# A change to a kernel

A Trainium2 kernel in Tile for eight cores. Each change is traced through the code before it is run; then its result is given, and at the end why.

## The inputs

From the reference program:

~~~python
D_MODEL = 2048
BATCH = 1
SEQ = 256
DEPTH = 2
N_A_LAYERS = DEPTH // 2
N_B_LAYERS = DEPTH - N_A_LAYERS
CONV_WIDTH = 31
N_HEADS = 16
HEAD_DIM = D_MODEL // N_HEADS
D_FF = -(-(8 * D_MODEL) // (3 * 256)) * 256
BRANCHES = ((128, 1), (512, 4), (2048, 16))
BLOCK = 128
RMS_EPS = 1e-6
LN_EPS = 1e-5
kernel_name = "yoco_conformer_dilated_alibi"
_drawn_inputs = setup_float32
def setup_float32(seed: int = 0) -> dict:
    key = jax.random.key(0)
    ks = jax.random.split(key, 24)
    D, F, W = D_MODEL, D_FF, CONV_WIDTH
    def dense(k, shape, fan_in):
        return jax.random.normal(k, shape, jnp.float32) * (fan_in ** -0.5)
    def gain(k, shape):
        return 1.0 + 0.02 * jax.random.normal(k, shape, jnp.float32)
    def bias(k, shape):
        return 0.02 * jax.random.normal(k, shape, jnp.float32)
    return {
        "x": jax.random.normal(ks[0], (BATCH, SEQ, D), jnp.float32),
        "a_norm_g": gain(ks[1], (N_A_LAYERS, D)),
        "conv_w1": dense(ks[2], (N_A_LAYERS, D, 2 * D), D),
        "conv_b1": bias(ks[3], (N_A_LAYERS, 2 * D)),
        "conv_dw": dense(ks[4], (N_A_LAYERS, W, D), W),
        "conv_dw_b": bias(ks[5], (N_A_LAYERS, D)),
        "conv_ln_g": gain(ks[6], (N_A_LAYERS, D)),
        "conv_ln_b": bias(ks[7], (N_A_LAYERS, D)),
        "conv_w2": dense(ks[8], (N_A_LAYERS, D, D), D),
        "conv_b2": bias(ks[9], (N_A_LAYERS, D)),
        "kv_norm_g": gain(ks[10], (D,)),
        "w_k": dense(ks[11], (D, D), D),
        "w_v": dense(ks[12], (D, D), D),
        "b_norm_g": gain(ks[13], (N_B_LAYERS, D)),
        "w_q": dense(ks[14], (N_B_LAYERS, D, D), D),
        "w_o": dense(ks[15], (N_B_LAYERS, D, D), D),
        "ffn_norm_g": gain(ks[16], (DEPTH, D)),
        "ffn_w_gate": dense(ks[17], (DEPTH, D, F), D),
        "ffn_w_up": dense(ks[18], (DEPTH, D, F), D),
        "ffn_w_down": dense(ks[19], (DEPTH, F, D), F),
        "final_norm_g": gain(ks[20], (D,)),
    }
def setup_float32(seed=0):
    import zlib
    import numpy as np
    out = dict(_drawn_inputs(seed))
    spreads = {}
    factors = {'a_norm_g': 3.868,
     'conv_b1': 3.753,
     'conv_ln_g': 3.528,
     'conv_ln_b': 4.124,
     'kv_norm_g': 7.289,
     'b_norm_g': 8.0,
     'ffn_norm_g': 3.105,
     'final_norm_g': 2.864}
    for name, (base, spread) in spreads.items():
        noise = np.random.default_rng([zlib.crc32(name.encode()), seed]).standard_normal(out[name].shape)
        drawn = base * np.exp(spread * noise) if base else spread * noise
        out[name] = __import__('jax').numpy.asarray(drawn.astype(out[name].dtype))
    for name, factor in factors.items():
        out[name] = (out[name] * factor).astype(out[name].dtype)
    return out
def setup_inputs():
    return {k: jnp.asarray(v).astype(jnp.bfloat16) for k, v in setup_float32(0).items()}
~~~

## The kernel

This version passes the check below. Parts that the changes do not touch are left out, as marked.

~~~python
import numpy as np
from concourse import mybir
import concourse.bass as bass
BF = mybir.dt.bfloat16
F16 = mybir.dt.float16
F32 = mybir.dt.float32
A = mybir.ActivationFunctionType
OP = mybir.AluOpType
AX = mybir.AxisListType
ET = mybir.EngineType
NC = 8
D = 2048
FF = 704
W = 31
WPS = (27, 25)
P = 128
CORES = ("core_a", "core_b", "hbm")
def input_shard_spec():
    last3 = (None, None, CORES)
    return {
        "conv_dw": last3,
        "conv_dw_b": (None, CORES),
# ... lines 23 to 35 left out
def _bias_table():
    q = np.arange(128, 256)[:, None]
    k = np.arange(256)[None, :]
    d = q - k
    mult = ((d <= 128).astype(np.float64) + (d % 4 == 0) + (d % 16 == 0)) * (d >= 0)
    lnm = np.log(np.maximum(mult, 1.0))
    out = np.zeros((8, 128, 2, 256), np.float32)
    for h in range(16):
        slope = 2.0 ** (-8.0 * (h + 1) / 16)
        out[h // 2, :, h % 2, :] = np.where(mult > 0, lnm - slope * d, -1e30)
    return out.reshape(8 * 128, 512)
def kernel(tc, ins, outs):
    nc = tc.nc
    V, S, T, G, SY = nc.vector, nc.scalar, nc.tensor, nc.gpsimd, nc.sync
# ... lines 50 to 65 left out
    with tc.sbuf_pool(name="sb", bufs=1) as pool, tc.psum_pool(name="ps", bufs=8) as pp:
        def sb(shape, dt, name, tag=None, bufs=None):
            kw = {}
            if tag:
                kw["tag"] = tag
            if bufs:
                kw["bufs"] = bufs
            return pool.tile(shape, dt, name=name, **kw)
        def bank(dt=F32):
            return pp.tile([P, 512] if dt == F32 else [P, 1024], dt, name="bank", tag="bank")
        def per_t(shape, dt, name):
            return [sb(shape, dt, f"{name}{t}") for t in range(2)]
# ... lines 78 to 91 left out
        with tc.collective(replica_groups=[list(range(8))], shared_outs=shared, sems=32) as cc, \
                tc.manual_schedule(engines={ET.PE, ET.DVE, ET.Activation, ET.Pool, ET.SP}):
            sem_i = [0]
            def send(dst, src, **pat):
                s = cc.sems[sem_i[0]]
                sem_i[0] += 1
                inc = cc.remote_dma_broadcast_einops(dst, src, remote_sem=s, **pat)
                cc.wait_inc(s, inc, acquire=[dst])
            wq_hist = []
            hold = [None]
            def after(ins_, other, why):
                tc.add_manual_dep(ins_, other.name,
                                  mybir.DependencyInfo(mybir.DependencyClass.Sync, mybir.DependencyReason.DATA),
                                  reason=why)
            deep = [3]
            rec = {}
            def wload(out, in_):
                depth = deep[0]
                ins_ = SY.dma_start(out=out, in_=in_).ins
                if hold[0] is not None:
                    after(ins_, hold[0], "leave the rings to the exchanges")
                    hold[0] = None
                if len(wq_hist) >= depth:
                    after(ins_, wq_hist[-depth], "keep the DMA rings shallow")
                wq_hist.append(ins_)
            warm = sb([P, 1], F32, "warm")
            V.memset(warm[:], 0.0)
            def table(func):
                S.activation(out=warm[:], in_=warm[:], func=func)
            x_sb = [sb([P, D], BF, f"x{t}", tag=f"xs{t}") for t in range(2)]
            k16 = sb([P, 496], F16, "k16")
            VR = [sb([P, P], BF, f"VR{i}") for i in range(5)]
            rows = {}
            pos = [0, 0, 0, 0, 0]
            def vload(eng, name, ap, n, which=0):
                rows[name] = (which, pos[which])
                eng.dma_start(out=VR[which][pos[which]:pos[which] + n, :], in_=ap)
                pos[which] += n
# ... lines 130 to 141 left out
            def late_loads():
                vload(G, "bg", ins["b_norm_g"].rearrange("o (k p) -> (o k) p", p=P), 16, 3)
                vload(G, "kvg", ins["kv_norm_g"].rearrange("(k p) -> k p", p=P), 16, 3)
            w1v = ins["conv_w1"][0].rearrange("(k p) f -> p k f", p=P)
            w1 = []
            def load_x(t):
                for hf in range(2):
                    (S if (t, hf) == (0, 1) else SY).dma_start(out=x_sb[t][:, 1024 * hf:1024 * hf + 1024],
                                 in_=ins["x"][0, t * P:(t + 1) * P, 1024 * hf:1024 * hf + 1024])
# ... lines 151 to 164 left out
            for c in range(2):
# ... lines 166 to 168 left out
                w2.append(w)
            def load_gu(l, g, depth, part=None):
                gv = ins["ffn_w_gate"][l].rearrange("(k p) f -> p k f", p=P)
                uv = ins["ffn_w_up"][l].rearrange("(k p) f -> p k f", p=P)
                c0, n, kk = ((0, 256, 4), (256, 448, 2))[g]
                deep[0] = depth
                halves = [sb([P, 8, 2 * n], BF, f"gu{l}_{g}{c}", tag=f"gu{g}{c}") for c in range(2)]
                todo = [(c, d, h) for c in range(2) for d in range(0, 8, kk) for h in range(2)]
                def some(m):
                    for c, d, h in todo[:m]:
                        ks = slice(8 * c + d, 8 * c + d + kk)
                        wload(halves[c][:, d:d + kk, h * n:(h + 1) * n], (gv, uv)[h][:, ks, c0:c0 + n])
                    del todo[:m]
                if part is None:
                    some(len(todo))
                    return halves
                some(part)
                return halves, some
            gu0a, more0 = load_gu(0, 0, 4, 4)
            gu = [gu0a, None]
            dn5 = sb([P, D], BF, "dn5")
# ... lines 190 to 194 left out
                def some(m):
                    for hf, k in todo[:m]:
                        lo = 64 if k == 5 else 0
                        r_ = k * P if k < 5 else FF - P
                        wload(w[k][lo:P, 1024 * hf:1024 * hf + 1024],
                              ins["ffn_w_down"][l, r_ + lo:r_ + P, 1024 * hf:1024 * hf + 1024])
                    del todo[:m]
# ... lines 202 to 215 left out
            def small(name, n=1):
                return sb([P, n], F32, name, tag=f"sm_{name}", bufs=2)
            def work(name, dt=F32, n=256, bufs=2):
                return sb([P, n], dt, name, tag=f"wk_{name}", bufs=bufs)
            def rsqrt(dst, src):
                n = src.shape[0]
                G.tensor_tensor(out=dst, in0=src, in1=mhalf[0:n, :], op=OP.pow)
            identb = sb([P, P], BF, "identb")
            V.tensor_copy(identb[:], ident16)
            VT = [None] * 5
            def vtrans(i):
                n = pos[i]
                vb = bank(BF)
                T.transpose(vb[:, 0:n], VR[i][0:n, :], identb[0:n, 0:n])
                VT[i] = sb([P, n], F32, f"VT{i}")
                V.tensor_copy(VT[i][:], vb[:, 0:n])
            def vec(name, i=0, n=1):
                w_, r_ = rows[name]
                return VT[w_][:, r_ + i:r_ + i + n]
# ... lines 235 to 242 left out
            def x_trans_pe(t, k0, k1):
                tb = bank(BF)
                for k in range(k1 - k0):
                    T.transpose(tb[:, k * P:(k + 1) * P], x_sb[t][:, (k0 + k) * P:(k0 + k + 1) * P], identb[:])
                return tb
            def x_trans(t, k0, k1, eng):
                x_trans_ev(t, k0, k1, eng, x_trans_pe(t, k0, k1))
            def x_trans_ev(t, k0, k1, eng, tb):
                n = k1 - k0
                if eng is V:
                    V.tensor_tensor(out=xgT[:, k0:k1, t * P:(t + 1) * P],
                                    in0=tb[:, 0:n * P].rearrange("p (k n) -> p k n", k=n),
                                    in1=vec("ag", k0, n).unsqueeze(2).to_broadcast([P, n, P]), op=OP.mult)
                else:
                    for k in range(n):
                        S.activation(out=xgT[:, k0 + k, t * P:(t + 1) * P], in_=tb[:, k * P:(k + 1) * P],
                                     func=A.Copy, scale=vec("ag", k0 + k))
            def warm_up(n):
                wz = bank()
                for i in range(n):
                    T.matmul(wz[:, 0:P], lhsT=oneb[:], rhs=oneb[:], start=True, stop=True)
            def x_sq(t):
                for hf in range(2):
                    S.activation(out=r7[t][:, 1024 * hf:1024 * hf + 1024].bitcast(BF), in_=x_sb[t][:, 1024 * hf:1024 * hf + 1024],
                                 func=A.Square, scale=float(D) ** -0.5, accum_out=ssx[t][:, hf:hf + 1])
            def x_ms(t):
                ms = small("ms")
                V.tensor_scalar(out=ms[:], in0=ssx[t][:, 0:1], scalar1=ssx[t][:, 1:2], scalar2=1e-6, op0=OP.add, op1=OP.add)
                dgx[t] = small("rs")
                rsqrt(dgx[t][:], ms[:])
            def x_dg(t):
                dg = work("dg", F16, P)
                V.tensor_scalar(out=dg[:], in0=ident16, scalar1=dgx[t][:], scalar2=None, op0=OP.mult)
                dgx[t] = dg
            def x_own(t):
                G.tensor_copy(xo[:, t, :], x_sb[t][:, bass.ds(pidg * 256, 256)])
            def x_rB(t):
                ps = bank()
                T.matmul(ps[:, 0:P], lhsT=oneb[:], rhs=dgx[t][:], start=True, stop=True)
                rB = sb([P, P], F32, "rB", tag="rB", bufs=2)
                S.activation(out=rB[:], in_=ps[:, 0:P], func=A.Copy)
                rBx[t] = rB
            def taps(eng, lst):
                for c, i in lst:
                    if eng is S:
                        S.activation(out=diag[:, c, i, :], in_=identb[:], func=A.Copy, scale=vec("dw", 2 * i + c))
                    else:
                        eng.tensor_scalar(out=diag[:, c, i, :], in0=identb[:], scalar1=vec("dw", 2 * i + c), scalar2=None, op0=OP.mult)
# ... lines 291 to 321 left out
            def conv_mm(t, cs=(0, 1)):
                if cs[0] == 0:
                    cps[t] = bank()
                    T.matmul(cps[t][:, 0:256], lhsT=oneb[0:1, :], rhs=dwb[:], start=True, stop=False, skip_group_check=True)
                pc = cps[t]
                n = WPS[t]
                for c in cs:
                    for i in range(n):
                        T.matmul(pc[:, c * P:(c + 1) * P], lhsT=ucv[:, c, t * P + i:t * P + i + P], rhs=diag[:, c, i, :],
                                 start=False, stop=False, skip_group_check=True)
            cv = {}
            def conv_dve(t, taps_):
                WP = WPS[t]
# ... lines 335 to 348 left out
            def conv_join(t):
                for c in range(2):
                    T.matmul(cps[t][:, c * P:(c + 1) * P], lhsT=cv["fin", t][:, c * P:(c + 1) * P], rhs=ident16,
                             start=False, stop=True, skip_group_check=True)
            def conv_stats(t):
                pc = cps[t]
                bs = sb([P, 6], F32, "bs", tag="bs", bufs=2)
                V.bn_stats(out=bs[:], in_=pc[:, 0:256])
                mv = small("mv", 2)
                V.bn_aggr(out=mv[:], in_=bs[:])
                mvi = V.scalar_tensor_tensor(out=mv[:, 1:2], in0=mv[:, 0:1], scalar=mv[:, 0:1], in1=mv[:, 1:2], op0=OP.mult, op1=OP.add)
                rec['mv', t] = mvi.ins
                send(r0[t][:], mv[:], repeat="R p f -> S p R f")
# ... lines 362 to 378 left out
            def ln_mm(t):
                zc, dl = lnp[t]
                tb = bank()
                for c in range(2):
                    T.matmul(tb[:, c * P:(c + 1) * P], lhsT=zc[:, c * P:(c + 1) * P], rhs=dl[:], start=True, stop=True)
                lnp[t] = tb
            def ln_b(t):
                tb = lnp[t]
                zs = work("zs", F16)
                for c in range(2):
                    rec['zs', t] = S.activation(out=zs[:, c * P:(c + 1) * P], in_=tb[:, c * P:(c + 1) * P], func=A.Silu,
                                 scale=vec("lng", c), bias=vec("lnb", c)).ins
                    if t == 0:
                        send(r1[t][:, :, c * P:(c + 1) * P], zs[:, c * P:(c + 1) * P], repeat="R p f -> S p R f")
                if t == 1:
                    send(r1[t][:], zs[:], repeat="R p f -> S p R f")
            hh = [[None, None] for _ in range(4)]
            def square(h32):
                sq = work("sq", BF)
                S.activation(out=sq[:], in_=h32, func=A.Square)
                return sq
            def stats(sq, dst):
                pst = bank()
                for c in range(2):
                    T.matmul(pst[:, 0:1], lhsT=sq[:, c * P:(c + 1) * P], rhs=invd[:], start=(c == 0), stop=(c == 1))
                sp = small("sp")
                V.tensor_scalar(out=sp[:], in0=pst[:, 0:1], scalar1=1e-6 / NC, scalar2=None, op0=OP.add)
                send(dst[:], sp[:], repeat="R p f -> S p R f")
# ... lines 407 to 433 left out
            def rstd_a(s_):
                s = small("st")
                V.tensor_reduce(out=s[:], in_=s_[:].rearrange("p r o -> p o r"), axis=AX.X, op=OP.add)
                rs = small("rs")
                rsqrt(rs[:], s[:])
                return rs
            def rstd_b(rs):
                dg = work("dg", F16, P)
                V.tensor_scalar(out=dg[:], in0=ident16, scalar1=rs[:], scalar2=None, op0=OP.mult)
                return dg
            def rstd_bcast(dg):
                ps = bank()
                T.matmul(ps[:, 0:P], lhsT=oneb[:], rhs=dg[:], start=True, stop=True)
                rB = sb([P, P], F32, "rB", tag="rB", bufs=2)
                S.activation(out=rB[:], in_=ps[:, 0:P], func=A.Copy)
                return rB
            def act_rhs(r, kt):
                return r[:, kt // 2, (kt % 2) * P:(kt % 2 + 1) * P]
            act = [None, None]
            last_mm = [None]
            GU = {"g0": (0, (0, 128)), "u0": (0, (256, 384)), "gx": (1, (256, 384)), "ux": (1, (640, 768)),
                  "g1": (1, (0, 128)), "u1": (1, (512,))}
            def gu_mm(r, wt, name, regs=(0, 1), ps=None, kts=range(16)):
                tl_, cols = GU[name]
                ps = ps or bank()
                for reg, col in enumerate(cols):
                    if reg not in regs:
                        continue
                    for kt in kts:
                        T.matmul(ps[:, reg * P:(reg + 1) * P], lhsT=wt[tl_][kt // 8][:, kt % 8, col:col + P],
                                 rhs=act_rhs(r, kt), start=(kt == 0), stop=(kt == 15), skip_group_check=True)
                return ps
            pair = [None, None]
            def gu_pair(r, wt, kts):
                if kts[0] == 0:
                    pair[:] = [bank(), bank()]
                for kt in kts:
                    for b_, name in enumerate(("gx", "ux")):
                        tl_, cols = GU[name]
                        for reg, col in enumerate(cols):
                            T.matmul(pair[b_][:, reg * P:(reg + 1) * P], lhsT=wt[tl_][kt // 8][:, kt % 8, col:col + P],
                                     rhs=act_rhs(r, kt), start=(kt == 0 and reg == 0), stop=(kt == 15), skip_group_check=True)
            gst = {}
            def both(rB):
                return rB[:].unsqueeze(1).to_broadcast([P, 2, P])
            def halves2(ap):
                return ap.rearrange("p (a n) -> p a n", a=2)
            def gu_ev(t, ps, name, rB):
                at = act[t]
                if name in ("g0", "g1", "gx"):
                    g = work("g")
                    s = work("s")
                    gst[t, name] = s
                    V.tensor_tensor(out=halves2(g[:]), in0=halves2(ps[:, 0:256]), in1=both(rB), op=OP.mult)
                    S.activation(out=s[:], in_=g[:], func=A.Tanh, scale=0.5)
                    if name == "gx":
                        w = work("w")
                        gst[t, "w"] = w
                        V.tensor_tensor(out=w[0:64, 0:P], in0=ps[64:128, P:2 * P], in1=rB[64:128, :], op=OP.mult)
                        V.scalar_tensor_tensor(out=s[64:128, P:2 * P], in0=s[0:64, P:2 * P], scalar=1.0, in1=g[0:64, P:2 * P],
                                               op0=OP.add, op1=OP.mult)
                        V.scalar_tensor_tensor(out=s[:, 0:P], in0=s[:, 0:P], scalar=1.0, in1=g[:, 0:P],
                                               op0=OP.add, op1=OP.mult)
                    else:
                        V.scalar_tensor_tensor(out=s[:], in0=s[:], scalar=1.0, in1=g[:], op0=OP.add, op1=OP.mult)
                elif name == "u0":
                    u = work("u")
                    V.tensor_tensor(out=halves2(u[:]), in0=halves2(ps[:, 0:256]), in1=both(rB), op=OP.mult)
                    V.scalar_tensor_tensor(out=at[:, 0:2 * P], in0=gst[t, "g0"][:], scalar=0.5, in1=u[:],
                                           op0=OP.mult, op1=OP.mult)
                elif name == "ux":
                    u = work("u")
                    w = gst[t, "w"]
                    s = gst[t, "gx"]
                    V.tensor_tensor(out=u[0:64, 0:P], in0=ps[64:128, 0:P], in1=rB[64:128, :], op=OP.mult)
                    V.tensor_tensor(out=u[64:128, 0:P], in0=ps[0:64, P:2 * P], in1=rB[0:64, :], op=OP.mult)
                    V.tensor_tensor(out=u[64:128, P:2 * P], in0=ps[64:128, P:2 * P], in1=rB[64:128, :], op=OP.mult)
                    V.tensor_tensor(out=w[64:128, P:2 * P], in0=ps[0:64, 0:P], in1=rB[0:64, :], op=OP.mult)
                    V.scalar_tensor_tensor(out=at[:, 4 * P:5 * P], in0=s[:, 0:P], scalar=0.5, in1=u[:, 0:P],
                                           op0=OP.mult, op1=OP.mult)
                    V.scalar_tensor_tensor(out=at[64:128, 5 * P:6 * P], in0=s[64:128, P:2 * P], scalar=0.5,
                                           in1=u[64:128, P:2 * P], op0=OP.mult, op1=OP.mult)
                else:
                    w = gst[t, "w"]
                    V.tensor_tensor(out=w[64:128, 0:P], in0=ps[0:64, 0:P], in1=rB[0:64, :], op=OP.mult)
                    V.tensor_tensor(out=w[0:64, P:2 * P], in0=ps[64:128, 0:P], in1=rB[64:128, :], op=OP.mult)
                    V.scalar_tensor_tensor(out=at[:, 2 * P:4 * P], in0=gst[t, "g1"][:], scalar=0.5, in1=w[:],
                                           op0=OP.mult, op1=OP.mult)
            def new_act(t):
                act[t] = sb([P, 6 * P], F16, "act", tag="act", bufs=2)
                G.memset(act[t][0:64, 5 * P:6 * P], 0.0)
            ev = [0]
            def evac(dst, src):
                ev[0] ^= 1
                if ev[0]:
                    rec['ev'] = V.tensor_copy(dst, src).ins
                else:
                    rec['ev'] = S.activation(out=dst, in_=src, func=A.Copy).ins
            dsrc = [None, None]
            kord = [(0, 1, 4, 5, 2, 3)]
            def dn0(t, w, bs=(0, 1, 2, 3), mid=None):
                if bs[0] == 0:
                    dsrc[t] = sb([P, 16 * P], F16, f"s3_{t}", tag=f"xs{t}")
                src = dsrc[t]
                pss = [bank() for b in bs]
                for kts in (kord[0][:4], kord[0][4:]):
                    for b, ps in zip(bs, pss):
                        for j in range(4):
                            ct = 4 * b + j
                            for kt in kts:
                                T.matmul(ps[:, j * P:(j + 1) * P], lhsT=w[kt][:, ct * P:(ct + 1) * P],
                                         rhs=act[t][:, kt * P:(kt + 1) * P], start=(kt == kord[0][0] and j == 0), stop=(kt == kord[0][5]),
                                         skip_group_check=True)
                        if mid and b == bs[0] and kts[0] == kord[0][0]:
                            mid()
                        if kts[-1] == kord[0][5]:
                            evac(src[:, b * 512:(b + 1) * 512], ps[:])
                if bs[-1] == 3:
                    send(r3[t][:], src[:].rearrange("p (s f) -> p s f", s=8), rearrange="R p S f -> S p R f")
            def reduce0(t):
                ps = bank()
                for R in range(8):
                    T.matmul(ps[:, 0:256], lhsT=ident16, rhs=r3[t][:, R, :], start=(R == 0), stop=(R == 7))
                h2 = hh[1][t]
                pay = work("pay", F16)
                V.tensor_tensor(out=h2[:], in0=ps[:, 0:256], in1=hh[1][t][:], op=OP.add)
                rec['p4', t] = V.tensor_copy(pay[:], h2[:]).ins
                send(r4[t][:], pay[:], repeat="R p f -> S p R f")
                hh[2][t] = h2
                return square(h2[:])
# ... lines 564 to 577 left out
            def fold_qkv(i, ks):
                w = wqkv[i]
                nm = "bg" if i < 2 else "kvg"
                for k in ks:
                    if k % 8 > 4:
                        S.activation(out=w[:, k, :].bitcast(F16), in_=w[:, k, :], func=A.Copy, scale=vec(nm, (i % 2) * 8 + k))
                        continue
                    V.tensor_scalar(out=w[:, k, :].bitcast(F16), in0=w[:, k, :], scalar1=vec(nm, (i % 2) * 8 + k),
                                    scalar2=None, op0=OP.mult)
# ... lines 587 to 589 left out
            def qk_mm(t, a):
                ps = bank()
                for c in range(2):
                    for kt in range(16):
                        w = wqkv[2 * a + kt // 8]
                        T.matmul(ps[:, c * P:(c + 1) * P], lhsT=w[:, kt % 8, c * P:(c + 1) * P].bitcast(F16),
                                 rhs=act_rhs(r4[t], kt), start=(kt == 0), stop=(kt == 15))
                return ps
            def qk_ev(t, a, ps, rB):
                dst = (qT, kT)[a]
                V.tensor_tensor(out=dst[:, :, t * P:(t + 1) * P], in0=ps[:, 0:256].rearrange("p (a n) -> p a n", a=2),
                                in1=rB[:].unsqueeze(1).to_broadcast([P, 2, P]), op=OP.mult)
            vps = [None, None]
            def v_mm(t, kts):
                if vps[t] is None:
                    vps[t] = bank()
                for kt in kts:
                    T.matmul(vps[t][:, 0:256], lhsT=act_rhs(r4[t], kt), rhs=wqkv[4 + kt // 8][:, kt % 8, :].bitcast(F16),
                             start=(kt == 0), stop=(kt == 15))
            def v_ev(t, rs):
                V.tensor_scalar(out=vv_[t][:], in0=vps[t][:, 0:256], scalar1=rs[:], scalar2=None, op0=OP.mult)
            def scores(t):
                nk = (t + 1) * P
                pss = []
                for h in range(2):
                    ps = bank()
                    T.matmul(ps[:, 0:nk], lhsT=qT[:, h, t * P:(t + 1) * P], rhs=kT[:, h, 0:nk], start=True, stop=True)
                    pss.append(ps)
                lg = sb([P, 2, 256], F32, "lg", tag="lg", bufs=1)
                pe = sb([P, 2, 256], F32, "pe", tag="pe", bufs=1)
                pn = sb([P, 2, 256], F16, "pn", tag="pn", bufs=2)
                nm = small("nm", 2)
                den = small("den", 2)
                rd = small("rd", 2)
                for h in range(2):
                    V.scalar_tensor_tensor(out=lg[:, h, 0:nk], in0=pss[h][:, 0:nk], scalar=float(P) ** -0.5,
                                           in1=btab[:, h, 256 - nk:256], op0=OP.mult, op1=OP.add)
                    V.tensor_reduce(out=nm[:, h:h + 1], in_=lg[:, h, 0:nk], axis=AX.X, op=OP.max, negate=True)
                    S.activation(out=pe[:, h, 0:nk], in_=lg[:, h, 0:nk], func=A.Exp, bias=nm[:, h:h + 1],
                                 accum_out=den[:, h:h + 1])
                for h in range(2):
                    V.reciprocal(out=rd[:, h:h + 1], in_=den[:, h:h + 1])
                    V.tensor_scalar(out=pn[:, h, 0:nk], in0=pe[:, h, 0:nk], scalar1=rd[:, h:h + 1], scalar2=None, op0=OP.mult)
                return pn
            pvt = [None, None]
            def pv_t(t, pn):
                tb = bank(F16)
                nb = t + 1
                for h in range(2):
                    for kb in range(nb):
                        T.transpose(tb[:, (h * nb + kb) * P:(h * nb + kb + 1) * P], pn[:, h, kb * P:(kb + 1) * P], ident16)
                pT = work("pT", F16, 512)
                S.activation(out=pT[:, 0:2 * nb * P], in_=tb[:, 0:2 * nb * P], func=A.Copy)
                pvt[t] = pT
            def pv(t):
                pT = pvt[t]
                nb = t + 1
                ps = bank()
                for h in range(2):
                    for kb in range(nb):
                        T.matmul(ps[:, h * P:(h + 1) * P], lhsT=vv_[kb][:, h * P:(h + 1) * P],
                                 rhs=pT[:, (h * nb + kb) * P:(h * nb + kb + 1) * P], start=(kb == 0), stop=(kb == nb - 1))
                at = work("att", F16)
                rec['att', t] = V.tensor_copy(at[:], ps[:, 0:256]).ins
                send(r5[t][:], at[:], repeat="R p f -> S p R f")
            def load_wo():
                w = sb([P, 16, 256], BF, "wo", tag="xgT")
                v = ins["w_o"][0].rearrange("(k p) f -> p k f", p=P)
                for c in range(4):
                    wload(w[:, 4 * c:4 * c + 4, :], v[:, 4 * c:4 * c + 4, :])
                return w
            wops = [None, None]
            def wo_mm(t, w, cs):
                if wops[t] is None:
                    wops[t] = bank()
                ps = wops[t]
                for c in cs:
                    for kt in range(16):
                        T.matmul(ps[:, c * P:(c + 1) * P], lhsT=w[:, kt, c * P:(c + 1) * P], rhs=act_rhs(r5[t], kt),
                                 start=(kt == 0), stop=(kt == 15))
            def wo_out(t):
                ps = wops[t]
                h3 = work("u")
                pay = work("pay", F16)
                V.tensor_tensor(out=h3[:], in0=ps[:, 0:256], in1=hh[2][t][:], op=OP.add)
                for c in range(2):
                    rec['p6', t] = V.tensor_scalar(out=pay[:, c * P:(c + 1) * P], in0=h3[:, c * P:(c + 1) * P],
                                                   scalar1=vec("fg", 2 + c), scalar2=None, op0=OP.mult).ins
                send(r6[t][:], pay[:], repeat="R p f -> S p R f")
                h3h = work("h3h", F16)
                V.tensor_copy(h3h[:], h3[:])
                return square(h3[:]), h3h
            def tok_res(t, h3h):
                tb = bank(F16)
                for c in range(2):
                    T.transpose(tb[:, c * P:(c + 1) * P], h3h[:, c * P:(c + 1) * P], ident16)
                h3t = work("h3t", F16)
                V.tensor_copy(h3t[:], tb[:, 0:256])
                send(r6b[t][:], h3t[:], rearrange="R (S t) c -> S (R t) c")
            def dn1_out(t, c0, n, src, ps):
                if c0 == 1792:
                    S.activation(out=src[:, c0:c0 + n], in_=ps[:, 0:n], func=A.Copy)
                elif t == 1 and c0 == 1536:
                    V.tensor_copy(src[:, c0:c0 + n], ps[:, 0:n])
                else:
                    evac(src[:, c0:c0 + n], ps[:, 0:n])
                if t == 1 and c0 in (512, 1536, 1792):
                    h_ = {512: slice(0, 1024), 1536: slice(1024, 1792), 1792: slice(1792, 2048)}[c0]
                    send(r7[t][:, h_], src[:, h_], rearrange="R (S t) c -> S (R t) c")
# ... lines 699 to 712 left out
                            if kts[-1] == kord[0][5]:
                                dn1_out(t, c0, n, src, ps)
                if t == 0 and bs[-1] == 3:
                    send(r7[t][:], src[:], rearrange="R (S t) c -> S (R t) c")
            fps = [None, None]
            frs = [None, None]
            def final_gain():
                ps = bank()
                T.matmul(ps[:, 0:256], lhsT=k16[0:8, 368:496], rhs=g8[:], start=True, stop=True)
                S.activation(out=gF[:], in_=ps[:, 0:256], func=A.Copy)
            def final_b(t, js):
                if js[0] == 0:
                    fps[t] = bank()
                    T.matmul(fps[t][:, 0:256], lhsT=ident16, rhs=r6b[t][:], start=True, stop=False, skip_group_check=True)
                ps = fps[t]
                for j in js:
                    T.matmul(ps[:, 0:256], lhsT=k16[:, 240 - 16 * j:368 - 16 * j], rhs=r7[t][:, 256 * j:256 * j + 256],
                             start=False, stop=(j == 7), skip_group_check=True)
                if js[-1] == 7:
                    ss = small("fss")
                    sj = work("fsj", BF)
                    S.activation(out=sj[:], in_=ps[:, 0:256], func=A.Square, accum_out=ss[:])
                    frs[t] = ss
            def final_c(t):
                p2 = bank()
                T.matmul(p2[:, 0:1], lhsT=k32[:], rhs=frs[t][:], start=True, stop=True)
                og = work("fog")
                V.tensor_tensor(out=og[:], in0=fps[t][:, 0:256], in1=gF[:], op=OP.mult)
                ms = small("fms")
                ob = work("fob", BF)
                if t == 1:
                    S.activation(out=ms[:], in_=p2[:, 0:1], func=A.Sqrt, bias=eps6[:])
                    rs = small("frs")
                    V.reciprocal(out=rs[:], in_=ms[:])
                    V.tensor_scalar(out=ob[:], in0=og[:], scalar1=rs[:], scalar2=None, op0=OP.mult)
                else:
                    V.tensor_scalar(out=ms[:], in0=p2[:, 0:1], scalar1=1e-6, scalar2=None, op0=OP.add)
                    rs = small("frs")
                    rsqrt(rs[:], ms[:])
                    V.tensor_scalar(out=ob[:], in0=og[:], scalar1=rs[:], scalar2=None, op0=OP.mult)
                if t == 0:
                    send(r8[t], ob[:], repeat="R (j t) c -> S (R t) (j c)", sizes={"j": 8})
                else:
                    for hf in range(4):
                        send(r8[t][:, 512 * hf:512 * hf + 512], ob[32 * hf:32 * hf + 32, :],
                             repeat="R (j t) c -> S (R t) (j c)", sizes={"j": 2})
            def store(t):
                for i, (c0, c1) in enumerate(((0, 2048),) if t == 0 else ((0, 512), (512, 1024), (1024, 1536), (1536, 2048))):
                    (SY, S)[i % 2].dma_start(out=out[0, t * P:(t + 1) * P, c0:c1], in_=r8[t][:, c0:c1])
            warm_up(26)
            tl = [(c, i) for c in range(2) for i in range(WPS[0])]
            x_sq(0)
            xt = [x_trans_pe(0, 0, 4)]
            vtrans(0)
            xt += [x_trans_pe(0, 4, 8), x_trans_pe(0, 8, 12), x_trans_pe(0, 12, 16)]
            x_trans_ev(0, 0, 4, V, xt[0])
            x_trans_ev(0, 4, 8, V, xt[1])
            x_ms(0)
            x_trans_ev(0, 8, 12, S, xt[2])
            x_trans_ev(0, 12, 16, V, xt[3])
            x_dg(0)
            vtrans(1)
            V.tensor_scalar(out=vec("dw", 0, 2 * W), in0=vec("dw", 0, 2 * W), scalar1=0.5, scalar2=None, op0=OP.mult)
            taps(V, tl[:4])
            w1_mm(0, [0, 1])
            vtrans(2)
            x_rB(0)
            b1gh = sb([P, 2], F32, "b1gh")
            taps(V, tl[4:11])
            taps(S, tl[20:24])
            w1_mm(0, [2])
            V.tensor_scalar(out=b1gh[:], in0=vec("b1g", 0, 2), scalar1=0.5, scalar2=None, op0=OP.mult)
            taps(V, tl[11:20])
            taps(S, tl[24:29])
            taps(G, tl[29:41])
            w1_mm(0, [3])
            glu(0)
            taps(S, tl[46:])
            taps(V, tl[41:46])
            conv_dve(0, range(WPS[0], W))
            x_own(0)
            x_own(1)
            x_trans(1, 0, 8, S)
            x_trans(1, 8, 16, V)
            conv_mm(0)
            conv_join(0)
            conv_stats(0)
            vtrans(4)
            x_sq(1)
            hold[0] = rec['mv', 0]
            more0(3)
            w1_mm(1, [0, 1])
            w1_mm(1, [2])
            ln_a(0)
            x_ms(1)
            ln_mm(0)
            x_dg(1)
            ln_b(0)
            hold[0] = rec['zs', 0]
            more0(1)
            gu[1], more1 = load_gu(0, 1, 4, 5)
            w1_mm(1, [3])
            x_rB(1)
            glu(1)
            warm_up(4)
            conv_dve(1, range(WPS[1], WPS[1] + 2))
            w2_mm(0, [0, 1])
            q0_ = w2_out(0)
            hold[0] = rec['p2', 0]
            more1(16)
            conv_dve(1, range(WPS[1] + 2, W))
            conv_mm(1, [0, 1])
            stats(q0_, s2[0])
            deep[0] = 4
            dn = load_dn(0)
            new_act(0)
            g0 = gu_mm(r2[0], gu, "g0", (0,))
            conv_join(1)
            conv_stats(1)
            gu_mm(r2[0], gu, "g0", (1,), g0)
            rs = rstd_a(s2[0])
            dg = rstd_b(rs)
            u0 = gu_mm(r2[0], gu, "u0")
            rB = rstd_bcast(dg)
            ln_a(1)
            gu_ev(0, g0, "g0", rB)
            gu_ev(0, u0, "u0", rB)
            gu_pair(r2[0], gu, range(8))
            ln_mm(1)
            ln_b(1)
            table(A.Exp)
            late_loads()
            G.memset(dn5[0:64, :], 0.0)
            gu_pair(r2[0], gu, range(8, 14))
            g1 = gu_mm(r2[0], gu, "g1", (0,), kts=range(8))
            gu_pair(r2[0], gu, range(14, 16))
            gu_ev(0, pair[0], "gx", rB)
            gu_ev(0, pair[1], "ux", rB)
            gu_mm(r2[0], gu, "g1", (0,), g1, range(8, 16))
            gu_mm(r2[0], gu, "g1", (1,), g1)
            gu_ev(0, g1, "g1", rB)
            w2_mm(1, [0, 1])
            q1_ = w2_out(1)
            load_qkv("k")
            load_qkv("q", (0,), (0,))
            u1 = gu_mm(r2[0], gu, "u1")
            gu_ev(0, u1, "u1", rB)
            new_act(1)
            dn0(0, dn, [0, 1], lambda: stats(q1_, s2[1]))
            rs = rstd_a(s2[1])
            dg = rstd_b(rs)
            gx = gu_mm(r2[1], gu, "gx", (0,))
            gu_mm(r2[1], gu, "gx", (1,), gx, range(8))
            kord[0] = (0, 1, 2, 3, 4, 5)
            dn0(0, dn, [2, 3])
            hold[0] = rec['ev']
            load_qkv("q", (0,), (1,))
            load_qkv("q", (1,))
            load_qkv("v", (0,))
            vtrans(3)
            fold_qkv(2, range(8))
            kord[0] = (4, 5, 2, 3, 0, 1)
            gu_mm(r2[1], gu, "gx", (1,), gx, range(8, 16))
            rB1 = rstd_bcast(dg)
            gu_ev(1, gx, "gx", rB1)
            ux = gu_mm(r2[1], gu, "ux")
            rq = reduce0(0)
            gu_ev(1, ux, "ux", rB1)
            fold_qkv(3, range(8))
            deep[0] = 3
            hold[0] = rec['p4', 0]
            load_qkv("v", (1,))
            btab = sb([P, 2, 256], F32, "btab_sb")
            SY.dma_start(out=btab[:].rearrange("p h k -> p (h k)"), in_=bt_d[bass.ds(pid * P, P), :])
            SY.dma_start(out=k16[:, 128:496], in_=c16_d[:, 128:496])
            SY.dma_start(out=k32[:], in_=c32_d[:, 128:256])
            gF = sb([P, 256], F32, "gF")
            g8 = sb([8, 256], BF, "g8")
            SY.dma_start(out=g8[:], in_=ins["final_norm_g"].rearrange("(j c) -> j c", j=8))
            wo = load_wo()
            g1 = gu_mm(r2[1], gu, "g1")
            stats(rq, s4[0])
            gu_ev(1, g1, "g1", rB1)
            u1 = gu_mm(r2[1], gu, "u1")
            gu_ev(1, u1, "u1", rB1)
            fold_qkv(0, range(8))
            fold_qkv(1, range(8))
            rs0 = rstd_a(s4[0])
            dg = rstd_b(rs0)
            fold_qkv(4, range(8))
            fold_qkv(5, range(8))
            g0 = gu_mm(r2[1], gu, "g0", (0,))
            pk = qk_mm(0, 1)
            pq = qk_mm(0, 0)
            rB = rstd_bcast(dg)
            qk_ev(0, 1, pk, rB)
            qk_ev(0, 0, pq, rB)
            v_mm(0, range(16))
            pn = scores(0)
            v_ev(0, rs0)
            gn11, more = load_gu(1, 1, 3, 7)
            gu_mm(r2[1], gu, "g0", (1,), g0)
            u0 = gu_mm(r2[1], gu, "u0", (0,))
            pv_t(0, pn)
            gu_ev(1, g0, "g0", rB1)
            gu_mm(r2[1], gu, "u0", (1,), u0)
            pv(0)
            hold[0] = rec['att', 0]
            more(4)
            gu_ev(1, u0, "u0", rB1)
            dn0(1, dn, [0, 1])
            wo_mm(0, wo, [0, 1])
            q0_, hr0 = wo_out(0)
            hold[0] = rec['p6', 0]
            more(5)
            gu = [load_gu(1, 0, 3), gn11]
            dn0(1, dn, [2])
            stats(q0_, s6[0])
            tok_res(0, hr0)
            dn0(1, dn, [3])
            deep[0] = 4
            dn = load_dn(1)
            new_act(0)
            rs = rstd_a(s6[0])
            dg = rstd_b(rs)
            gu_pair(r6[0], gu, range(13))
            rB = rstd_bcast(dg)
            rq = reduce0(1)
            g1 = gu_mm(r6[0], gu, "g1", (0,), kts=range(8))
            gu_pair(r6[0], gu, range(13, 16))
            gu_ev(0, pair[0], "gx", rB)
            gu_ev(0, pair[1], "ux", rB)
            gu_mm(r6[0], gu, "g1", (0,), g1, range(8, 16))
            gu_mm(r6[0], gu, "g1", (1,), g1)
            stats(rq, s4[1])
            gu_ev(0, g1, "g1", rB)
            u1 = gu_mm(r6[0], gu, "u1")
            gu_ev(0, u1, "u1", rB)
            rs1 = rstd_a(s4[1])
            dg = rstd_b(rs1)
            pk = qk_mm(1, 1)
            pq = qk_mm(1, 0)
            rB1 = rstd_bcast(dg)
            qk_ev(1, 1, pk, rB1)
            qk_ev(1, 0, pq, rB1)
            v_mm(1, range(16))
            pn = scores(1)
            v_ev(1, rs1)
            g0 = gu_mm(r6[0], gu, "g0")
            gu_ev(0, g0, "g0", rB)
            u0 = gu_mm(r6[0], gu, "u0", (0,))
            pv_t(1, pn)
            gu_mm(r6[0], gu, "u0", (1,), u0)
            pv(1)
            hold[0] = rec['att', 1]
            dn_more[0](1)
            gu_ev(0, u0, "u0", rB)
            new_act(1)
            dn1(0, dn, [0, 1])
            wo_mm(1, wo, [0, 1])
            q1_, hr1 = wo_out(1)
            dn1(0, dn, [2])
            stats(q1_, s6[1])
            tok_res(1, hr1)
            dn1(0, dn, [3])
            rs = rstd_a(s6[1])
            dg = rstd_b(rs)
            gx = gu_mm(r6[1], gu, "gx")
            rB = rstd_bcast(dg)
            gu_ev(1, gx, "gx", rB)
            ux = gu_mm(r6[1], gu, "ux")
            gu_ev(1, ux, "ux", rB)
            final_gain()
            final_b(0, range(8))
            g1 = gu_mm(r6[1], gu, "g1")
            gu_ev(1, g1, "g1", rB)
            u1 = gu_mm(r6[1], gu, "u1")
            final_c(0)
            store(0)
            gu_ev(1, u1, "u1", rB)
            g0 = gu_mm(r6[1], gu, "g0")
            gu_ev(1, g0, "g0", rB)
            table(A.Sqrt)
            u0 = gu_mm(r6[1], gu, "u0")
            gu_ev(1, u0, "u0", rB)
            dn1(1, dn)
            final_b(1, range(4))
            final_b(1, range(4, 7))
            final_b(1, range(7, 8))
            final_c(1)
            store(1)
~~~

## The check

Each version is built for the chip and then run in the instruction-level simulator with its race detector on. The run must end, and the outputs must be finite and agree with the reference within bounds. A version can fail by a data race, a semaphore race, a deadlock, NaN or inf, wrong values, a read of memory that it has not written, or a refusal by the build. The simulator fills memory that was never written with NaN and refuses most reads of bytes that still belong to an earlier tile. Tile gives a tile its slot at its first write; tiles of one tag take their slots in the order in which the code first writes them, while other ready work may be reordered; a deadlock over slots is found when the kernel is built.

## Change 1, to the kernel above

~~~diff
--- before.py
+++ after.py
@@ -910,7 +910,7 @@
             v_mm(0, range(16))
             pn = scores(0)
             v_ev(0, rs0)
-            gn11, more = load_gu(1, 1, 3, 7)
+            gn11, more = load_gu(1, 1, 3, 6)
             gu_mm(r2[1], gu, "g0", (1,), g0)
             u0 = gu_mm(r2[1], gu, "u0", (0,))
             pv_t(0, pn)
~~~

### Trace

1. The diff has one hunk. `load_gu(1, 1, 3, 7)` becomes `load_gu(1, 1, 3, 6)`: `part` drops from 7 to 6. It touches the `wload` DMA sequence into the tiles of tags `gu10` and `gu11` (layer 1, g=1), the `wq_hist` order and the point where `hold[0]` is consumed. No shape, PSUM bank or explicit semaphore index is edited.

2. The list, run by hand. For g=1, `c0, n, kk = 256, 448, 2`, and `todo = [(c, d, h) for c in range(2) for d in range(0, 8, kk) for h in range(2)]` has 2 x 4 x 2 = 16 entries. `some(m)` takes `todo[:m]` and then runs `del todo[:m]`, so calls walk the list without repetition.

3. Does every entry still get loaded? Before: 7, then `more(4)`, then `more(5)`: 7+4+5 = 16. After: 6+4+5 = 15. A slice takes no more than it is asked for, so one entry remains in `todo`. The last index is 15: c=1, d=6, h=1.

4. Is there a later call that drains it? The name `more` is bound at `gn11, more = load_gu(1, 1, 3, 6)`; its calls are `more(4)` after `pv(0)` and `more(5)` after `wo_out(0)`. The following line `gu = [load_gu(1, 0, 3), gn11]` passes `part=None`, which drains its own fresh `todo` for g=0 and not this closure. `dn_more[0](1)` belongs to the down weights: its name is tied to `load_dn`, partly left out, but the printed `some` there writes `w[k]` from `ffn_w_down`. Nothing printed drains entry 15.

5. Which bytes are missing: `halves[1][:, 6:8, 448:896]`, fed from `uv[:, 14:16, 256:704]`. That is the up projection for k-tiles 14 and 15 on all 128 partitions, in the new tile `gu1_1` chunk 1, tag `gu11`, shape [128, 8, 896] bf16.

6. Is the region read? `GU` has `"ux": (1, (640, 768))` and `"u1": (1, (512,))`. Columns 640..895 and 512..639 lie within 448..895. `gu_pair(r6[0], gu, range(13))` covers kt 0..12; `gu_pair(r6[0], gu, range(13, 16))` reaches kt=14, `wt[1][1][:, 6, 640:768]`, which is unwritten. `u1 = gu_mm(r6[0], gu, "u1")` also reads columns 512..639 for kt 14 and 15, and the t=1 calls repeat both. The "gx" columns 256..383 and 384..511 straddle 448: its second region takes 384..511, so columns 448..511 at kt 14, 15 are missing too. The first unwritten read in program order is thus gx's second region at kt=14.

7. What do those bytes hold? Tag `gu11` has `bufs=1` from the pool, so layer 1's chunk 1 takes the slot that layer 0's chunk 1 used. Layer 0's tile was filled in full: `load_gu(0, 1, 4, 5)` then `more1(16)` covers the 11 left. The physical bytes therefore are layer 0's up weights, finite, not NaN.

8. Would that give stale values, ending as wrong values, or a refused read? The check states that the simulator refuses a read of bytes that still belong to an earlier tile. The layer 1 tile owns the slot once its first write, entry 8 (c=1, d=0, h=0), lands; entry 15's range was last written under the layer 0 tile. The matmul reading it meets that refusal before any output can be compared.

9. Order of the other loads: after the edit entry 6 is issued by `more(4)`, so the hold from `rec['att', 0]` attaches to entry 6 instead of 7. Entry 6 is c=0, d=6, h=0; nothing on PE before `pv(0)` reads layer 1's `gu10`, because the calls between are `r2[1]` ones on the old `gu`. Does that old `gu` still need the g0/u0 tiles? Those are tags `gu00` and `gu01`, outside this list. The last old g=1 reader, `u1 = gu_mm(r2[1], gu, "u1")`, is already past. No cycle arises from moving the hold by one entry: `att` depends on `r4`, `wqkv` and scores, none of which waits for entry 6 in the printed lines.

10. Depth chaining: `wq_hist[-depth]` always names an earlier DMA, so one entry fewer leaves no dangling wait, and tile release follows actual accesses.

11. Forecast: the count 15 against 16 is certain on every schedule, and the first consumer is `gu_pair(r6[0], gu, range(13, 16))` at kt=14. The run should stop at a read of bytes that still belong to the layer 0 tile; wrong values rank second, only if that read were let through.

Verdict before the run: it reads memory that it has not written, or goes out of bounds (chance of passing: 2 in 100).

### Result

The version read memory that it had not written, or went out of bounds.

~~~text
concourse.bass_interp.WorkerFailure: Worker process crashed during simulation: 1 (exit code 1), 2 (exit code 1), 3 (exit code 1), 4 (exit code 1), 5 (exit code 1), 6 (exit code 1), 7 (exit code 1), 8 (exit code 1)
Worker 1 raised RuntimeError: Attempt to read data for sbuf tensor gu1_11_1604 (id: 168) accessed memory that's potentially conflicting with
- gu0_11_611 (line 73, id: 91)
(The other workers' errors are in this exception's `raised`, and on stderr.)
~~~

## Trying a fix

Steps 3, 5 and 8 found this fault: `gu1_11` in the message is layer 1's chunk 1, `gu0_11` is the layer 0 tile of tag `gu11`, and all eight workers stop there. The repair must request the sixteenth entry; `more(5)` after `att` moves the deferred entry there.

~~~diff
--- before.py
+++ after.py
@@ -919,5 +919,5 @@
             pv(0)
             hold[0] = rec['att', 0]
-            more(4)
+            more(5)
             gu_ev(1, u0, "u0", rB1)
             dn0(1, dn, [0, 1])
~~~

The calls now take 6+5+5 = 16 entries, so `halves[1][:, 6:8, 448:896]` is written before its first reader. Entry 6 waits for `rec['att', 0]`, and entries from 11 on are issued where the passing kernel issued them. The new risk is a cycle through that moved wait, but attention for t=0 reads none of the layer 1 gate and up tiles. No tile or space is added, so a pass is very likely. Chance of passing: 96 in 100.

The patched version passed the check.

The pass confirms that requesting sixteen entries ends the refused read; it does not show which matmul met it, and the patched version was not run on a chip. The patch cures the fault and keeps the 6. It gives up nothing of the change; `more(6)` in place of the second call, `more(5)`, would also complete the count. "all eight workers stop there" overreads: eight crashed, but only worker 1's error is printed.

## Why change 1 failed

The deciding rule, a refusal to read bytes that still belong to an earlier tile, comes from the check and the message; the count comes from the code. Before the change, 7+4+5 = 16 protected these reads. By the code, a chip would multiply by layer 0's up weights there and give wrong values (not run).

The trace in hindsight. The forecast was right. Steps 2 to 5 decided it and hold. Step 7 named the earlier owner, and the message settles step 8's question between stale values and a refused read. Step 6's first reader stays likely, since no instruction is named. Step 4 leaned on `load_dn`, partly left out, but its printed `some` writes `w[k]`. Step 9's hold on entry 6 is not reported as a fault; the patched version likewise hangs that hold on entry 6 and passes.

To carry over. When a change alters how many items one call of a staged loader takes, add up every call on that same closure against the length of its list, then find which tile region the remainder leaves holding an earlier tile's bytes.
